# A change to a kernel

A Trainium2 kernel in raw Bass. Each change is traced through the code before it is run; then its result is given, and at the end why.

## The inputs

From the reference program:

~~~python
D_MODEL = 1024
BATCH = 1
SEQ = 512
DEPTH = 1
DEC_BATCH = 1
DEC_SEQ = 2048
PAST_LEN = 128
N_Q_HEADS = 8
N_KV_HEADS = 2
HEAD_DIM = 64
WINDOW = 128
ATTN_BLOCK = 128
GLA_HEADS = 4
GLA_HEAD_K = 64
GLA_HEAD_V = 128
GLA_GATE_RANK = 16
GLA_GATE_NORMALIZER = 16.0
GLA_CHUNK = 16
N_EXPERTS = 16
EXPERT_HIDDEN = 1024
CAPACITY_FACTOR = 2
NORM_EPS = 1e-6
ATTN_Q_WIDTH = N_Q_HEADS * HEAD_DIM
ATTN_KV_WIDTH = N_KV_HEADS * HEAD_DIM
GLA_KEY_WIDTH = GLA_HEADS * GLA_HEAD_K
GLA_VAL_WIDTH = GLA_HEADS * GLA_HEAD_V
IN_SPLITS = (ATTN_Q_WIDTH, ATTN_KV_WIDTH, ATTN_KV_WIDTH, GLA_KEY_WIDTH, GLA_KEY_WIDTH,
             GLA_VAL_WIDTH, GLA_VAL_WIDTH, GLA_GATE_RANK, GLA_GATE_RANK, D_MODEL, D_MODEL)
IN_WIDTH = (ATTN_Q_WIDTH + 2 * ATTN_KV_WIDTH + 2 * GLA_KEY_WIDTH + 2 * GLA_VAL_WIDTH
            + 2 * GLA_GATE_RANK + 2 * D_MODEL)
kernel_name = 'hybrid_swa_gla_ec_encoder'
~~~

The reference program's inputs, by name, type and shape:

~~~text
x_prompt: float32 [1, 512, 1024]
x_sample: float32 [1, 2048, 1024]
c_prompt: float32 [1, 1024]
c_sample: float32 [1, 1024]
w_ada: float32 [1, 1024, 6144]
b_ada: float32 [1, 6144]
norm_pre_mix: float32 [1, 1024]
norm_post_mix: float32 [1, 1024]
w_in: float32 [1, 1024, 4384]
attn_sink: float32 [1, 8]
gla_wa2_fwd: float32 [1, 16, 256]
gla_ba_fwd: float32 [1, 256]
gla_wa2_bwd: float32 [1, 16, 256]
gla_ba_bwd: float32 [1, 256]
gla_norm: float32 [1, 128]
w_branch_attn: float32 [1, 512, 1024]
w_branch_gla: float32 [1, 512, 1024]
w_out: float32 [1, 1024, 1024]
norm_pre_ffn: float32 [1, 1024]
norm_post_ffn: float32 [1, 1024]
w_router: float32 [1, 1024, 16]
w_gate_e: float32 [1, 16, 1024, 1024]
w_up_e: float32 [1, 16, 1024, 1024]
w_down_e: float32 [1, 16, 1024, 1024]
~~~

## The kernel

This version passes the check below. Parts that the changes do not touch are left out, as marked.

~~~python
from contextlib import ExitStack
import concourse.bass as bass
from concourse import mybir
from concourse.alu_op_type import AluOpType as ALU
ACT = mybir.ActivationFunctionType
AX = mybir.AxisListType.X
F32 = mybir.dt.float32
F32R = mybir.dt.float32r
BF16 = mybir.dt.bfloat16
I32 = mybir.dt.int32
U32 = mybir.dt.uint32
P = 128
D = 1024
KD = D // P
N_PROMPT, N_SAMPLE = 512, 2048
T = N_PROMPT + N_SAMPLE
BLK = 512
NB = T // BLK
TPB = BLK // P
# ... lines 20 to 27 left out
N_EXP, HID = 16, 1024
CAP_P, CAP_S = 2 * N_PROMPT // N_EXP, 2 * N_SAMPLE // N_EXP
CAP = CAP_P + CAP_S
WCH = 2048
# ... lines 32 to 37 left out
def wait(eng, sem, value):
    if isinstance(value, int) and value <= 0:
        return
    eng.wait_ge(sem, value)
# ... lines 42 to 47 left out
class Mem:
# ... lines 49 to 54 left out
    def sb(self, name, shape, dt=F32):
        return self.stack.enter_context(self.nc.sbuf_tensor(f"{self.name}_{name}", shape, dt))
    def ps(self, name, shape, dt=F32):
        return self.stack.enter_context(self.nc.psum_tensor(f"{self.name}_{name}", shape, dt))
    def sem(self, name):
        self.sems.append(self.held.enter_context(self.nc.semaphore(f"{self.name}_{name}")))
        return self.sems[-1]
def clear_spent(pool, K):
    if K.spent is not None:
        for sem in K.spent.sems:
# ... lines 65 to 68 left out
    K.spent = M
# ... lines 70 to 74 left out
    K.ident = K.sb("ident", [P, P])
    K.a1 = K.sb("a1", [P, NB, KD])
    K.b1 = K.sb("b1", [P, NB, KD])
    K.a2 = K.sb("a2", [P, 2, KD])
    K.b2 = K.sb("b2", [P, 2, KD])
    K.cS = K.sb("cS", [P, KD, 2])
    K.neghalf = K.sb("neghalf", [P, 32])
    K.carried = K.sem("wait_carried")
    K.spent = None
    K.w_raw = K.sb("w_raw", [P, 2, WCH])
    K.h_raw = K.sb("h_raw", [P, 3, 2, BLK])
    K.h0_stored = K.sem("h0_stored")
    K.pa_w, K.gla_w = [K.sem(f"pa_w{i}") for i in range(2)], [K.sem(f"gla_w{i}") for i in range(2)]
    K.gla_h = [K.sem(f"gla_h{i}") for i in range(3)]
    K.mix_w, K.mix_a = [K.sem(f"mix_w{i}") for i in range(2)], [K.sem(f"mix_a{i}") for i in range(2)]
def load_pa_w(sp, I, K, m):
    wv = I["w_in"][0].rearrange("(k p) n -> p k n", p=P)
    name, sem = CHUNKS[m % len(CHUNKS)], K.pa_w[m % 2]
# ... lines 93 to 127 left out
def load_mix_a(sp, K, S, b, i):
    o = S["oa" if i < 2 else "og"]
    src = o[2 * (i % 2):2 * (i % 2) + 2, :, b * BLK:(b + 1) * BLK].rearrange("c p n -> p c n")
    sp.dma_start(K.h_raw[:, i % 2], src).then_inc(K.mix_a[i % 2], 16)
def routing_memory(nc, K):
    K.gate1 = K.sb("gate1", [P, 2, D])
    K.logit = K.sb("logit", [P, NT, N_EXP])
    K.place = K.sb("place", [P, CAP_S], BF16)
    K.pos = K.sb("pos", [P, NT, N_EXP])
    K.vals = K.sb("vals", [P, NT, N_EXP, 5], BF16)
def phase_front(nc, K, I, S):
    CW, NCH = 256, 2 * D // 256
    with Mem(nc, "front") as M:
# ... lines 141 to 146 left out
        eye, pick = M.sb("eye", [P, 2, 4]), M.sb("pick", [P, 2])
# ... lines 148 to 156 left out
        s_c, s_small, s_x = M.sem("c_loaded"), M.sem("small_loaded"), M.sem("x_loaded")
# ... lines 158 to 160 left out
        s_sq, s_ms, s_rstd, s_xn = M.sem("squares"), M.sem("mean_square"), M.sem("rstd"), M.sem("x_normed")
        s_t, s_ha, s_hd = M.sem("transposed"), M.sem("h_even"), M.sem("h_odd")
        with nc.Block() as block:
            @block.sync
            def _(sp):
# ... lines 166 to 175 left out
                for i in range(4):
                    sp.wait_ge(s_ha, i + 1)
                    sp.wait_ge(s_hd, i + 1)
                    src = K.h_raw[:, i] if i < 3 else h67[:]
# ... lines 180 to 323 left out
def phase_proj_attn(nc, K, I, S):
# ... lines 325 to 333 left out
    with Mem(nc, "pa") as M:
        h_raw = K.h_raw
# ... lines 336 to 366 left out
        s_c, s_z = M.sem("consts_loaded"), M.sem("wa2_zeroed")
# ... lines 368 to 383 left out
        s_x, s_hst = [M.sem(f"x_loaded{i}") for i in range(2)], [K.sem(f"h_stored{i}") for i in range(2)]
        s_sq, s_ms, s_rstd, s_xn = M.sem("squares"), M.sem("mean_square"), M.sem("rstd"), M.sem("x_normed")
# ... lines 386 to 409 left out
        with nc.Block() as block:
            @block.sync
            def _(sp):
# ... lines 413 to 415 left out
                def load_x(i):
                    wait(sp, s_hst[i % 2], 16 * (i // 2))
                    sp.dma_start(x[:, i % 2], x_rows(i)).then_inc(s_x[i % 2], 16)
# ... lines 419 to 598 left out
            def _(dve):
# ... lines 600 to 663 left out
                def norm_x(i):
                    dve.wait_ge(s_rstd, i + 1)
                    dve.tensor_scalar(x[:, i % 2], x[:, i % 2], rstd[:, 0:1], None, ALU.mult).then_inc(s_xn, 1)
# ... lines 667 to 720 left out
            def _(pool):
# ... lines 722 to 737 left out
                def rms(i):
# ... lines 739 to 742 left out
                    pool.tensor_tensor(rstd[:, 0:1], rstd[:, 0:1], rstd[:, 1:2], ALU.add).then_inc(s_ms, 1)
# ... lines 744 to 803 left out
            def _(pe):
# ... lines 805 to 861 left out
                def turn_x(i, half):
                    n = UNIT_NO["turn", i, half]
                    bank_free(n)
                    pe.wait_ge(s_xn, i + 1)
# ... lines 866 to 939 left out
def phase_gla(nc, K, I, S):
# ... lines 941 to 948 left out
    WB, RING, SG = 3, 3, 4
    with Mem(nc, "gla") as M:
# ... lines 951 to 956 left out
        X = M.sb("X", [P, 2, 2, NLEV + 2, 2, P])
# ... lines 958 to 964 left out
        on = M.sb("on", [P, 2, 4, HV])
        og = M.sb("og", [P, 2, 4, P])
        gnorm = M.sb("gnorm", [P, 1])
        ip, it, xor = M.sb("ip", [P, P], I32), M.sb("it", [P, P], I32), M.sb("xor", [P, P], I32)
# ... lines 969 to 971 left out
        h_raw = K.h_raw
# ... lines 973 to 975 left out
        sg = M.sb("sg", [P, SG, BLK])
# ... lines 977 to 985 left out
        s_c, s_m, s_z = M.sem("consts_loaded"), M.sem("mask_step"), M.sem("zeroed")
# ... lines 987 to 1034 left out
        def split_h_hi(act, b, ks):
            for j in ks:
# ... lines 1037 to 1042 left out
                act.copy(h_hi[:, j], h_raw[:, i % RING, j % 2]).then_inc(d_hhi, 1)
        def split_h_lo(dve, b):
            for j in range(KD):
                i = 4 * b + j // 2
                dve.wait_ge(d_hhi, b * KD + j + 1)
                dve.tensor_tensor(h_lo[:, j], h_raw[:, i % RING, j % 2], h_hi[:, j].bitcast(F32), ALU.subtract).then_inc(d_hlo, 1)
        def ends_block(n):
            return n % 16 == 15 and n < N_U - 1
        with nc.Block() as block:
# ... lines 1052 to 1065 left out
            def _(sp):
# ... lines 1067 to 1110 left out
                with nc.allow_non_contiguous_dma(reason="a small vector onto partitions"):
                    sp.dma_start(gnorm[:], I["gla_norm"].rearrange("b p -> p b")).then_inc(s_c, 16)
# ... lines 1113 to 1119 left out
                for n in range(NBW):
# ... lines 1121 to 1126 left out
                    if n == 4:
                        for i in range(2):
                            sp.wait_ge(K.ada_stored[i], 512)
                        with nc.allow_non_contiguous_dma(reason="small vectors onto partitions"):
                            for g in range(2):
                                sp.dma_start(col[:, g].rearrange("p j k -> p (j k)"),
                                             S["ada"][g:g + 1, D:3 * D].rearrange("b (k p) -> p (b k)", p=P)).then_inc(s_col, 16)
                            sp.dma_start(bias2[:].rearrange("p j k -> p (j k)"),
                                         I["b_ada"][:, 3 * D:5 * D].rearrange("b (k p) -> p (b k)", p=P)).then_inc(s_col, 16)
# ... lines 1136 to 1168 left out
            def _(dve):
                def b_sums(n):
# ... lines 1171 to 1173 left out
                    dve.tensor_tensor_scan(B[:, u, 2:4].rearrange("p c n -> p (c n)"),
                                           keep[:, 2:4].rearrange("p c n -> p (c n)"),
                                           L[:, u, 2:4].rearrange("p c n -> p (c n)"), 0.0, ALU.mult, ALU.add).then_inc(b_B, 1)
# ... lines 1177 to 1205 left out
                def sums(t):
# ... lines 1207 to 1213 left out
                    dve.tensor_tensor_scan(B[:, u].rearrange("p c n -> p (c n)"), keep[:].rearrange("p c n -> p (c n)"),
                                           L[:, u].rearrange("p c n -> p (c n)"), 0.0, ALU.mult, ALU.add).then_inc(f_B, 1)
# ... lines 1216 to 1237 left out
                def norm(t):
# ... lines 1239 to 1241 left out
                    dve.tensor_tensor(on[:, u].rearrange("p (c f) n -> p f c n", f=2), p_o,
                                      rstd[:, u].unsqueeze(3).broadcast_to([P, 2, 2, HV]), ALU.mult).then_inc(f_on, 1)
# ... lines 1244 to 1251 left out
                def modulation():
                    dve.wait_ge(s_col, 64)
                    dve.tensor_tensor(col[:], col[:], bias2[:].unsqueeze(1).broadcast_to([P, 2, 2, KD]), ALU.add).then_inc(s_biased, 1)
# ... lines 1255 to 1303 left out
                dve.wait_ge(s_c, 16)
# ... lines 1305 to 1337 left out
            def _(act):
                def read_unit(n):
# ... lines 1340 to 1343 left out
                    act.copy(sg[:, n % SG], pd[n % 2][:]).then_inc(d_ev, 1)
# ... lines 1345 to 1417 left out
            def _(pool):
                def store_gate(n):
                    pool.wait_ge(d_ev, n + 1)
                    b, i = n // 16, n % 16
                    pool.dma_start(S["gate"][i][:, b * BLK:(b + 1) * BLK], sg[:, n % SG]).then_inc(d_st[n % SG], 16)
# ... lines 1423 to 1427 left out
                def times_k(t):
# ... lines 1429 to 1432 left out
                    pool.tensor_tensor(xk, xk, k[:, u].rearrange("p c n -> p (c n)").unsqueeze(1)
                                       .broadcast_to([P, KF + 1, 2 * P]), ALU.mult).then_inc(f_x, 1)
                def rms(t):
# ... lines 1436 to 1439 left out
                    pool.tensor_scalar(r, s2, 1.0 / HV, EPS, ALU.mult, ALU.add).then_inc(f_ms, 1)
# ... lines 1441 to 1589 left out
def phase_mix(nc, K, I, S):
    NM, NUB = 12, 24
    BANKS, RAW, WB = 5, 3, 3
    LAST = NB - 1
    with Mem(nc, "mix") as M:
        a_raw = K.h_raw
        a_hi, a_lo = M.sb("a_hi", [P, 8, BLK], F32R), M.sb("a_lo", [P, 8, BLK], F32R)
        w_third = M.sb("w_third", [P, WCH])
        w_raw = [K.w_raw[:, 0], K.w_raw[:, 1], w_third[:]]
        w_hi, w_lo = M.sb("w_hi", [P, WB, WCH], F32R), M.sb("w_lo", [P, WB, WCH], F32R)
        m_hi, m_lo = M.sb("m_hi", [P, KD, BLK], F32R), M.sb("m_lo", [P, KD, BLK], F32R)
        sg = M.sb("sg", [P, 2, 2, BLK])
        mix = M.sb("mix", [P, TPB, D])
# ... lines 1603 to 1617 stand in the diff
        s_half, s_u, s_ra, s_rd = M.sem("half_done"), M.sem("unit_done"), M.sem("unit_read_act"), M.sem("unit_read_dve")
        s_mg, s_mhi, s_mlo = M.sem("merged"), M.sem("merged_hi"), M.sem("merged_lo")
        s_q1, s_v1, s_r1 = M.sem("squares1"), M.sem("mean1"), M.sem("rstd1")
        s_x = [M.sem(f"x_loaded{i}") for i in range(2)]
        s_n, s_x1, s_q2, s_v2, s_r2 = M.sem("mix_normed"), M.sem("x1"), M.sem("squares2"), M.sem("mean2"), M.sem("rstd2")
        s_xn, s_t, s_te, s_l, s_le = M.sem("xn"), M.sem("turned"), M.sem("turned_read"), M.sem("logits"), M.sem("logits_kept")
        s_last = K.last_stored = K.sem("last_x1_stored")
        s_row, s_add, s_gate, s_g2 = M.sem("rows_spread"), M.sem("gate_biased"), M.sem("gate_made"), M.sem("gate2_stored")
        s_x1st, s_xnst = K.sem("x1_stored"), K.sem("xn_stored")
        K.x1_stored, K.xn_stored = s_x1st, s_xnst
        def width(m):
            return WCH if m % NM >= 8 else KD * P
        def group(b):
            return 0 if b == 0 else 1
# ... lines 1632 to 1636 left out
        def read(pe, u):
            v = u - BANKS
            if v < 0:
                return
            b, i = v // NUB, v % NUB
            if i < 16:
# ... lines 1643 to 1658 stand in the diff
                def load_w(g):
                    if g >= NB * NM:
                        return
                    wait(sp, s_wlo, g - RAW + 1)
                    load_mix_w(sp, I, g % NM, w_raw[g % RAW], s_w[g % RAW])
                def load_a(b, i):
                    wait(sp, s_alo, b * 4 + i - 1)
                    load_mix_a(sp, K, S, b, i)
                def load_gate(b, c):
                    g = b * KD + c
                    if g >= NB * KD:
                        return
                    wait(sp, s_mlo, g - 1)
# ... lines 1672 to 1685 stand in the diff
                load_a(0, 3)
                load_w(2)
                for i in range(4):
# ... lines 1689 to 1695 stand in the diff
                    for g in range(2):
                        sp.dma_start(gate[:, g], S["ada"][g:g + 1, 3 * n * D:(3 * n + 1) * D].broadcast_to([P, D])).then_inc(s_row, 16)
                    sp.dma_start(beside[:, 0], I["b_ada"][:, at:at + D].broadcast_to([P, D])).then_inc(s_row, 16)
                    sp.dma_start(beside[:, 1], I[("norm_post_mix", "norm_post_ffn")[n]].broadcast_to([P, D])).then_inc(s_row, 16)
                for b in range(NB):
                    for m in range(NM):
# ... lines 1702 to 1704 left out
                        if b == 0 and m == 8:
                            sp.wait_ge(s_gate, 4)
                            sp.dma_start(S["gate2"], mix[:, 0:2].rearrange("p g d -> p (g d)")).then_inc(s_g2, 16)
                        if b and m in (2, 4):
                            load_x(b - 1, (m + 2) // 2)
                        if 1 <= m < 7:
                            load_gate(b, m + 1)
                        if m >= 8 and b < LAST:
                            load_a(b + 1, m - 8)
                    load_gate(b + 1, 0)
# ... lines 1715 to 1724 stand in the diff
            def _(act):
                def split(g):
                    if g >= NB * NM:
# ... lines 1728 to 1730 left out
                    elif g >= WB:
# ... lines 1732 to 1740 left out
                def gate(g):
# ... lines 1742 to 1744 left out
                    act.activation(sg[:, g % 2], sg[:, g % 2], ACT.Sigmoid).then_inc(s_sg, 1)
                def evict(b, n, t):
                    u = b * NUB + 16 + 4 * n + t
                    act.wait_ge(s_u, u + 1)
                    if n == 0 and t == 0:
# ... lines 1750 to 1752 left out
                        wait(act, s_xn, b * TPB)
                        wait(act, s_t, b * TPB * 2)
                    act.copy(mix[:, t, n * 512:(n + 1) * 512], bank(u)[:]).then_inc(s_ra, 1)
# ... lines 1756 to 1766 stand in the diff
                def post_b(b, t):
                    for i in range(2):
                        act.wait_ge(s_t, (b * TPB + t) * 2 + i + 1)
                        if i == 0:
                            wait(act, s_l, b * TPB + t)
                        act.copy(xT[:, 4 * i:4 * i + 4], p_x[i][:]).then_inc(s_te, 1)
                def keep_hi(g):
# ... lines 1774 to 1776 left out
                    act.copy(m_hi[:, g % KD], sg[:, g % 2, 0]).then_inc(s_mhi, 1)
# ... lines 1778 to 1782 left out
                for b in range(NB):
                    for m in range(NM):
# ... lines 1785 to 1788 left out
                        if b and m in (1, 3, 5, 7):
                            post_a(b - 1, m // 2)
# ... lines 1791 to 1794 left out
                        if m >= 8 and b < LAST:
# ... lines 1796 to 1799 left out
                            for t in range(TPB):
                                evict(b, 0, t)
                        if m == 11:
# ... lines 1803 to 1810 stand in the diff
                def split(g):
                    if g >= NB * NM:
                        return
# ... lines 1814 to 1817 left out
                def split_a(b, i):
                    dve.wait_ge(s_ahi, b * 4 + i + 1)
                    dve.tensor_tensor(a_lo[:, 2 * i:2 * i + 2], a_raw[:, i % 2], a_hi[:, 2 * i:2 * i + 2].bitcast(F32),
                                      ALU.subtract).then_inc(s_alo, 1)
                def merge(b, c):
                    g = b * KD + c
                    dve.wait_ge(s_sg, g + 1)
                    for j in range(2):
                        u = b * NUB + 2 * c + j
                        dve.wait_ge(s_u, u + 1)
                        dve.tensor_tensor(sg[:, g % 2, j], sg[:, g % 2, j], bank(u)[:], ALU.mult).then_inc(s_rd, 1)
                    dve.wait_ge(s_rd, 2 * g + 2)
                    dve.tensor_tensor(sg[:, g % 2, 0], sg[:, g % 2, 0], sg[:, g % 2, 1], ALU.add).then_inc(s_mg, 1)
                def keep_lo(g):
                    dve.wait_ge(s_mhi, g + 1)
                    dve.tensor_tensor(m_lo[:, g % KD], sg[:, g % 2, 0], m_hi[:, g % KD].bitcast(F32),
                                      ALU.subtract).then_inc(s_mlo, 1)
                def scale_mix(b, t):
                    n = b * TPB + t
                    dve.wait_ge(s_r1, n + 1)
                    if n == 0:
                        dve.wait_ge(s_gate, 4)
                    dve.scalar_tensor_tensor(out=mix[:, t], in0=mix[:, t], scalar=r1[:, t:t + 1],
# ... lines 1841 to 1856 stand in the diff
                split(1)
                for b in range(NB):
                    for m in range(NM):
                        if 1 <= m <= 8:
# ... lines 1861 to 1895 stand in the diff
                    pool.tensor_scalar(r, ss, 1.0 / D, EPS, ALU.mult, ALU.add).then_inc(s_v, 1)
                    pool.wait_ge(s_v, n)
                    pool.tensor_tensor(r, r, K.neghalf[:, 0:1], ALU.pow).then_inc(s_o, 1)
                def rms1(b, t):
                    n = b * TPB + t
                    pool.wait_ge(s_q1, n + 1)
                    wait(pool, s_n, n - TPB + 1)
                    rms(ss1[:, t:t + 1], r1[:, t:t + 1], s_v1, s_r1, n + 1)
                def rms2(b, t):
                    n = b * TPB + t
                    pool.wait_ge(s_q2, n + 1)
                    wait(pool, s_xn, n - TPB + 1)
                    wait(pool, s_le, n - TPB + 1)
                    rms(ss2[:, t:t + 1], r2[:, t:t + 1], s_v2, s_r2, n + 1)
# ... lines 1910 to 1916 stand in the diff
                    pool.wait_ge(s_row, 64 * (n + 1))
                    for g in range(2):
                        pool.tensor_tensor(gate[:, g], gate[:, g], beside[:, 0], ALU.add).then_inc(s_add, 1)
# ... lines 1920 to 1922 left out
                for b in range(LAST):
                    for t in range(TPB):
                        rms1(b, t)
                    for t in range(TPB):
                        n = b * TPB + t
                        add_x(pool, b, t)
                        pool.wait_ge(s_x1, n + 1)
                        pool.dma_start(S["x1"][n * P:(n + 1) * P, :], mix[:, t]).then_inc(s_x1st, 16)
# ... lines 1931 to 1942 stand in the diff
                def turn_x1(b, t):
                    n = b * TPB + t
                    pe.wait_ge(s_x1, n + 1)
                    for i in range(2):
                        wait(pe, s_te, 2 * n - 1 + i)
                        for k in range(4 * i, 4 * i + 4):
                            ins = pe.transpose(p_x[i][:, k % 4], mix[:, t, k * P:(k + 1) * P], K.ident[:])
                        ins.then_inc(s_t, 1)
# ... lines 1951 to 1964 stand in the diff
                    for j in range(2):
                        u = b * NUB + 2 * c + j
                        read(pe, u)
                        for k in range(4 * j, 4 * j + 4):
                            if c == 0:
                                pe.wait_ge(s_alo, b * 4 + k // 2 + 1)
# ... lines 1971 to 1991 left out
                for b in range(NB):
                    for m in range(NM):
                        pe.wait_ge(s_wlo, b * NM + m + 1)
                        if b and m in (2, 4, 6, 8):
# ... lines 1996 to 2010 stand in the diff
    PT = N_PROMPT // P
    STEPS = 15
    NZ = 4
    with Mem(nc, "route") as M:
# ... lines 2015 to 2029 left out
        zero = M.sb("zero", [P, NZ * D])
        p_c, p_3 = M.ps("p_c", [P, GE]), M.ps("p_3", [P, 2, 3, N_EXP])
        p_w, p_t = M.ps("p_w", [P, NT, N_EXP]), M.ps("p_t", [P, NT, N_EXP])
        s_v, s_g, s_e, s_o = M.sem("vector_step"), M.sem("consts"), M.sem("exp_done"), M.sem("order")
        s_x, s_z, s_zst = M.sem("shifted"), M.sem("zeroed"), M.sem("y_zeroed")
# ... lines 2035 to 2038 left out
        with nc.Block() as block:
# ... lines 2040 to 2047 left out
            def _(pool):
                pool.memset(ones[:], 1.0)
                pool.memset(tri[:], 1.0)
                pool.memset(cap[:, 0:N_EXP], float(CAP_P))
# ... lines 2052 to 2067 left out
            def _(act):
                act.wait_ge(s_x, 1)
# ... lines 2070 to 2094 left out
            def _(dve):
# ... lines 2096 to 2101 left out
                dve.tensor_tensor(aff[:], K.logit[:], mx[:].unsqueeze(2).broadcast_to([P, NT, N_EXP]),
                                  ALU.subtract).then_inc(s_x, 1)
# ... lines 2104 to 2159 left out
                def within(ts, cs, n):
                    return dve.tensor_tensor(sel[:, ts], rank[:, ts], need[:, cs].unsqueeze(1).broadcast_to([P, n, N_EXP]),
# ... lines 2162 to 2164 left out
                link(dve.tensor_tensor(sel[:], sel[:], ge[:], ALU.add))
                dve.tensor_copy(ge[:], sel[:]).then_inc(s_ge, 1)
                ranks(1)
                link(dve.scalar_tensor_tensor(out=rank[:], in0=rank[:], scalar=1.0, in1=sel[:], op0=ALU.add, op1=ALU.mult))
                link(dve.tensor_scalar(K.pos[:], rank[:], -1.0, None, ALU.add))
        done(K, M)
N_KEPT = 12
def final_memory(nc, K):
    K.x1 = K.sb("x1", [P, N_KEPT, D])
    K.s_x1 = K.sem("x1_kept")
    K.s_gate2 = K.sem("gate2_kept")
def phase_experts(nc, K, I, S):
    NM, NF = 12, HID // P
    ROWS = [P, P, CAP_P]
    AT = [0, P, 2 * P]
    with Mem(nc, "moe") as M:
        w_raw = K.w_raw
        w_hi, w_lo = M.sb("w_hi", [P, 2, WCH], F32R), M.sb("w_lo", [P, 2, WCH], F32R)
        xs = K.h_raw[:].rearrange("p r k n -> p r (k n)")
        h2 = M.sb("h2", [P, KD, CAP])
        x_hi, x_lo = M.sb("x_hi", [P, KD, CAP], F32R), M.sb("x_lo", [P, KD, CAP], F32R)
        sg, hd = M.sb("sg", [P, 2, CAP]), M.sb("hd", [P, 2, CAP])
        h_hi, h_lo = M.sb("h_hi", [P, NF, CAP + CAP_P], F32R), M.sb("h_lo", [P, NF, CAP_S], F32R)
        ys = M.sb("ys", [P, 3, D])
        yp = M.sb("yp", [CAP_P, 512])
# ... lines 2190 to 2195 left out
        pg = [M.ps(f"pg{i}", [P, 512]) for i in range(4)]
        pd = [M.ps(f"pd{i}", [P, 512]) for i in range(3)]
        pr = M.ps("pr", [P, 3, 5])
        s_w, s_whi, s_wlo = [M.sem(f"w_loaded{i}") for i in range(2)], M.sem("w_hi"), M.sem("w_lo")
        s_oh, s_ls, s_lc, s_ix = M.sem("one_hot"), M.sem("list_sums"), M.sem("list_step"), M.sem("list_made")
        s_ic, s_g, s_t = M.sem("idx_copied"), M.sem("gathered"), M.sem("rows_turned")
        s_h2, s_xhi, s_xlo = M.sem("h2_made"), M.sem("x_hi"), M.sem("x_lo")
# ... lines 2203 to 2208 stand in the diff
            if m < 8:
                wait(eng, s_u, e * 16 + 2 * m + 2)
            elif m % 2 == 0:
                wait(eng, s_c, e * 2 + (m - 8) // 2 + 1)
            else:
                wait(eng, s_d, e * 6 + (m - 9) // 2 * 3 + 3)
        def is_exp(e, n):
            return isinstance(e, int) and e == n
        with nc.Block() as block:
            @block.sync
            def _(sp):
# ... lines 2220 to 2222 left out
                def body(e):
                    for m in range(NM):
                        wait(sp, s_wlo, e * NM + m - 1)
                        if m < 8:
                            src = (gate, up)[m % 2][e, :, :, m // 2 * 256:m // 2 * 256 + 256]
                            dst = w_raw[:, m % 2].rearrange("p (k n) -> p k n", n=256)
                        else:
                            h, g = (m - 8) // 2, m % 2
                            src = down[e, :, 4 * g:4 * g + 4, h * 512:h * 512 + 512]
                            dst = w_raw[:, m % 2].rearrange("p (k n) -> p k n", n=512)
                        sp.dma_start(dst, src).then_inc(s_w[m % 2], 16)
# ... lines 2234 to 2236 left out
                        if is_exp(e, N_EXP - 1) and m < N_KEPT:
                            sp.dma_start(K.x1[:, m], S["x1"][m * P:(m + 1) * P, :]).then_inc(K.s_x1, 16)
# ... lines 2239 to 2242 left out
            def _(pool):
                def gather(e):
# ... lines 2245 to 2254 left out
                    for r in range(3):
                        held(pool, K)
                        pool.indirect_dma_start(out=xs[0:ROWS[r], r], out_offset=None, in_=S["xn"],
                                                in_offset=bass.IndirectOffsetOnAxis(ap=ig[0:ROWS[r], r:r + 1], axis=0))\
                            .then_inc(s_g, 16)
                def scatter(e):
# ... lines 2261 to 2263 left out
                    pool.wait_ge(s_sic, e + 1)
                    for r in range(3):
                        pool.wait_ge(s_de, e * 6 + 3 + r + 1)
# ... lines 2267 to 2272 stand in the diff
                        gather(0)
                        clear_spent(pool, K)
                    if not is_exp(e, N_EXP - 1):
# ... lines 2276 to 2280 left out
            def _(act):
# ... lines 2282 to 2293 left out
                def body(e):
# ... lines 2295 to 2300 left out
                    for m in range(NM):
                        if m + 1 < NM:
                            split(e, m + 1)
                        elif not is_exp(e, N_EXP - 1):
                            split(e + 1, 0)
                        if m < 8:
                            for i in range(2):
                                f = e * NF + m // 2 * 2 + i
                                if m % 2 == 0:
                                    act.wait_ge(s_u, e * 16 + 2 * m + i + 1)
                                    wait(act, s_hd, f - 1)
                                    act.activation(sg[:, i], pg[i][:, 0:CAP], ACT.Sigmoid).then_inc(s_sg, 1)
# ... lines 2313 to 2316 left out
                        elif m % 2 == 1:
                            for r in range(3):
# ... lines 2319 to 2322 left out
                                if r == 2:
                                    act.copy(yp[:], pd[2][CAP_P:2 * CAP_P, :]).then_inc(s_yl, 1)
                                    act.wait_ge(s_yp, e * 2 + h + 1)
                                src = yp[:] if r == 2 else pd[r][:]
# ... lines 2327 to 2333 left out
            def _(dve):
# ... lines 2335 to 2345 left out
                def make_list(e):
                    dve.wait_ge(s_ls, e + 1)
                    dve.tensor_copy(lst[:, 0:2], pr[:, 0:2])
                    dve.tensor_copy(lst[0:CAP_P, 2], pr[0:CAP_P, 2]).then_inc(s_lc, 1)
                    dve.wait_ge(s_lc, 2 * e + 2)
                    dve.tensor_tensor(lf[:, :, 0], lst[:, :, 0], lst[:, :, 1], ALU.add)
                    dve.tensor_tensor(lf[:, :, 1], lst[:, :, 2], lst[:, :, 3], ALU.add).then_inc(s_lc, 1)
# ... lines 2353 to 2356 left out
                    dve.tensor_tensor(gv[:], lf[:, :, 1], lst[:, :, 4], ALU.add).then_inc(s_ix, 1)
                def rows(e, k):
# ... lines 2359 to 2362 left out
                    dve.tensor_scalar(h2[:, k, CAP_S:CAP], pg[k % 4][:, CAP_S:CAP], K.a2[:, 0, k:k + 1], K.b2[:, 0, k:k + 1],
                                      ALU.mult, ALU.add).then_inc(s_h2, 1)
# ... lines 2365 to 2370 left out
                def body(e):
# ... lines 2372 to 2380 left out
                    for m in range(NM):
# ... lines 2382 to 2385 left out
                        if m < 8 and m % 2 == 1:
                            for i in range(2):
# ... lines 2388 to 2390 left out
                                dve.tensor_tensor(sg[:, i], sg[:, i], pg[i][:, 0:CAP], ALU.mult).then_inc(s_t1, 1)
                                dve.wait_ge(s_t1, f + 1)
                                dve.wait_ge(s_u, e * 16 + 2 * m + i + 1)
                                dve.tensor_tensor(hd[:, i], sg[:, i], pg[2 + i][:, 0:CAP], ALU.mult).then_inc(s_hd, 1)
                            for i in range(2):
# ... lines 2396 to 2399 left out
                                dve.tensor_tensor(h_hi[:, n, CAP:CAP + CAP_P], hd[:, i, CAP_S:CAP],
                                                  h_hi[:, n, CAP_S:CAP].bitcast(F32), ALU.subtract).then_inc(s_hlo, 1)
                        if more:
                            if m in (0, 2):
                                one_hot(e + 1, range(10) if m == 0 else range(10, NT))
                            elif m == 4:
                                make_list(e + 1)
                            elif m in (8, 9):
                                for k in range(4):
                                    rows(e + 1, (m - 8) * 4 + k)
                            elif m == 10:
                                x_split(e + 1)
                        if m in (9, 11):
                            n = e * 2 + (m - 9) // 2
                            dve.wait_ge(s_yl, n + 1)
                            dve.tensor_tensor(yp[:], yp[:], pd[2][0:CAP_P, :], ALU.add).then_inc(s_yp, 1)
                peeled(dve, N_EXP, body)
            @block.tensor
            def _(pe):
                def sums(e):
# ... lines 2420 to 2426 left out
                    for t in range(N_PROMPT // P):
                        ins = pe.matmul(pr[0:CAP_P, 2], oh[:, t, 0:CAP_P], K.vals[:, t, bass.ds(e, 1), :].rearrange("p a n -> p (a n)"),
                                        start=t == 0, stop=t == N_PROMPT // P - 1)
                    ins.then_inc(s_ls, 1)
                def turn(e, ks):
                    pe.wait_ge(s_g, e * 48 + 48)
                    for k in ks:
                        if k < 4:
                            wait(pe, s_hd, e * NF)
# ... lines 2436 to 2447 stand in the diff
                        pe.wait_ge(s_wlo, e * NM + m + 1)
                        if m < 8:
                            for i in range(2):
                                f = m // 2 * 2 + i
                                bank = pg[2 * (m % 2) + i]
# ... lines 2453 to 2463 left out
                        else:
                            h, g = (m - 8) // 2, m % 2
                            for r in range(3):
                                if g == 0:
                                    wait(pe, s_de, e * 6 + h * 3 + r - 2)
                                rs = slice(AT[r], AT[r] + ROWS[r])
                                for k in range(4):
# ... lines 2471 to 2474 left out
                                    if r == 2:
                                        both = h_hi[:, f, CAP_S:CAP + CAP_P]
# ... lines 2477 to 2483 left out
                            if g == 0:
                                mm.then_inc(s_c, 1)
# ... lines 2486 to 2489 left out
def phase_final(nc, K, I, S, outs):
    NY, NO = 6, 4
    with Mem(nc, "fin") as M:
# ... lines 2493 to 2496 left out
        s_q, s_v, s_r, s_m, s_o = M.sem("squares"), M.sem("mean"), M.sem("rstd"), M.sem("normed"), M.sem("made")
        s_y, s_x = [M.sem(f"y_loaded{i}") for i in range(NY)], M.sem("x1_loaded")
        with nc.Block() as block:
# ... lines 2500 to 2505 left out
            def _(act):
                for t in range(NT):
                    if t < NT - N_KEPT:
                        n = N_KEPT + t
                        act.dma_start(x1[:, t], S["x1"][n * P:(n + 1) * P, :]).then_inc(s_x, 16)
# ... lines 2511 to 2519 left out
            def _(pool):
                for t in range(NT):
                    pool.wait_ge(s_q, t + 1)
                    pool.tensor_scalar(r[:, t:t + 1], ss[:, t:t + 1], 1.0 / D, EPS, ALU.mult, ALU.add).then_inc(s_v, 1)
                    pool.wait_ge(s_v, t + 1)
                    pool.tensor_tensor(r[:, t:t + 1], r[:, t:t + 1], K.neghalf[:, 0:1], ALU.pow).then_inc(s_r, 1)
# ... lines 2526 to 2532 left out
            def _(dve):
                dve.wait_ge(K.s_gate2, 16)
                dve.wait_ge(K.s_x1, 16 * N_KEPT)
                for t in range(NT):
                    dve.wait_ge(s_r, t + 1)
# ... lines 2538 to 2543 left out
                    else:
                        dve.wait_ge(s_x, 16 * (NT - N_KEPT))
                        kept = x1[:, t - N_KEPT]
                    dve.tensor_tensor(o[:, t % NO], o[:, t % NO], kept, ALU.add).then_inc(s_o, 1)
def encoder_layer(nc, *args):
    I = dict(zip(_INS, args))
# ... lines 2550 to 2552 left out
    S = {name: scratch(name, shape) for name, shape in (
        ("hT", [NB, P, KD * BLK]), ("gate2", [P, 2 * D]), ("ada", [2, 4 * D]),
        ("gq", [2, P, T]), ("gk", [2, P, T]), ("gv", [T, 4 * P]), ("gr", [4, P, T]),
        ("la", [4, P, T]), ("oa", [4, P, T]), ("og", [4, P, T]),
        ("gate", [2 * KD, P, T]),
        ("x1", [T, D]), ("xn", [T, D]), ("y", [T, D]))}
# ... lines 2559 to 2590 left out
~~~

## The check

Each version is built for the chip and then run in the instruction-level simulator with its race detector on. The run must end, and the outputs must be finite and agree with the reference within bounds. A version can fail by a data race, a semaphore race, a deadlock, NaN or inf, wrong values, a read of memory that it has not written, or a refusal by the build. The simulator fills memory that was never written with NaN and refuses most reads of bytes that still belong to an earlier tile.

## Change 1, to the kernel above

~~~diff
--- before.py
+++ after.py
@@ -1603,15 +1603,18 @@
         x = M.sb("x", [P, 2, D])
         xn = M.sb("xn", [P, D])
         xT = M.sb("xT", [P, KD, P])
-        wr, wra = M.sb("wr", [P, KD, N_EXP]), M.sb("wra", [P, 2, KD, N_EXP])
+        wr, wra = K.pos[:, 9:17], M.sb("wra", [P, 2, KD, 32])
+        l4, pick = K.pos[:, 0:8].rearrange("p t e -> p (t e)"), K.pos[:, 8]
         rb = M.sb("rb", [P, 2, N_EXP])
         ss1, r1 = M.sb("ss1", [P, TPB]), M.sb("r1", [P, TPB])
         ss2, r2 = M.sb("ss2", [P, TPB]), M.sb("r2", [P, TPB])
         junk = M.sb("junk", [P, D], BF16)
         pu = [M.ps(f"pu{i}", [P, BLK]) for i in range(BANKS)]
         p_x = [M.ps(f"p_x{i}", [P, 4, P]) for i in range(2)]
-        p_l = M.ps("p_l", [P, N_EXP])
+        p_r = M.ps("p_r", [P, P + N_EXP])
+        p_4, p_l = p_r[:, 0:P], p_r[:, P:P + N_EXP]
         s_c, s_r = M.sem("router_loaded"), M.sem("router_step")
+        s_l4, s_lb, s_lr, s_pick = M.sem("parts_kept"), M.sem("parts_summed"), M.sem("sums_kept"), M.sem("router_padded")
         s_a, s_ahi, s_alo = K.mix_a, M.sem("a_hi"), M.sem("a_lo")
         s_w, s_whi, s_wlo = K.mix_w + [M.sem("w_loaded2")], M.sem("w_hi"), M.sem("w_lo")
         s_g, s_sg = [M.sem(f"gate_loaded{i}") for i in range(2)], M.sem("gate")
@@ -1643,16 +1646,25 @@
                 pe.wait_ge(s_rd, b * 16 + i + 1)
             else:
                 pe.wait_ge(s_ra, b * 8 + i - 16 + 1)
+        def x_of(b, t):
+            if b == LAST and t >= 2:
+                return K.h_raw[:, 2 if t == 2 else 0].rearrange("p c n -> p (c n)")
+            return x[:, t % 2]
+        def xn_of(b, t):
+            if b == LAST and t:
+                return w_third[:, 0:D] if t == 3 else sg[:, t - 1].rearrange("p j n -> p (j n)")
+            return xn[:]
         def add_x(eng, b, t):
             n = b * TPB + t
             eng.wait_ge(s_n, n + 1)
             eng.wait_ge(s_x[t % 2], (b * 2 + t // 2) * 16 + 16)
-            eng.tensor_tensor(mix[:, t], mix[:, t], x[:, t % 2], ALU.add).then_inc(s_x1, 1)
+            eng.tensor_tensor(mix[:, t], mix[:, t], x_of(b, t), ALU.add).then_inc(s_x1, 1)
         def norm_x(eng, b, t):
             n = b * TPB + t
             eng.wait_ge(s_r2, n + 1)
-            wait(eng, s_xnst, n * 16)
-            eng.tensor_scalar(xn[:], mix[:, t], r2[:, t:t + 1], None, ALU.mult).then_inc(s_xn, 1)
+            if b < LAST or t == 0:
+                wait(eng, s_xnst, n * 16)
+            eng.tensor_scalar(xn_of(b, t), mix[:, t], r2[:, t:t + 1], None, ALU.mult).then_inc(s_xn, 1)
         with nc.Block() as block:
             @block.sync
             def _(sp):
@@ -1672,14 +1684,17 @@
                     sp.dma_start(sg[:, g % 2], S["gate"][2 * c:2 * c + 2, :, b * BLK:(b + 1) * BLK].rearrange("c p n -> p c n"))\
                         .then_inc(s_g[g % 2], 16)
                 def load_x(b, t):
-                    wait(sp, s_x1, b * TPB + t - 1)
+                    if b < LAST or t < 2:
+                        wait(sp, s_x1, b * TPB + t - 1)
+                    elif t == 3:
+                        sp.wait_ge(s_alo, NB * 4)
                     if b == 0:
                         sp.wait_ge(s_gate, 2)
                         src = I["x_prompt"][0][t * P:(t + 1) * P, :]
                     else:
                         at = (b - 1) * BLK + t * P
                         src = I["x_sample"][0][at:at + P, :]
-                    sp.dma_start(x[:, t % 2], src).then_inc(s_x[t % 2], 16)
+                    sp.dma_start(x_of(b, t), src).then_inc(s_x[t % 2], 16)
                 for u in range(2):
                     sp.wait_ge(K.og_stored[u], 8 * NT)
                 load_a(0, 2)
@@ -1689,7 +1704,7 @@
                     sp.wait_ge(K.gate_stored[i], 4 * 16 * NB)
                 load_gate(0, 0)
                 load_gate(0, 1)
-                sp.dma_start(wr[:], I["w_router"][0].rearrange("(k p) n -> p k n", p=P)).then_inc(s_c, 16)
+                sp.dma_start(wr, I["w_router"][0].rearrange("(k p) n -> p k n", p=P)).then_inc(s_c, 16)
                 def load_rows(n):
                     gate, beside = (K.gate1, x) if n == 0 else (mix, mix[:, 2:4])
                     at = (2 + 3 * n) * D
@@ -1715,10 +1730,10 @@
                     load_gate(b + 1, 1)
                     load_x(b, 0)
                     load_x(b, 1)
+                load_x(LAST, 2)
+                load_x(LAST, 3)
                 for t in range(TPB):
                     n = LAST * TPB + t
-                    if t >= 2:
-                        load_x(LAST, t)
                     sp.wait_ge(s_x1, n + 1)
                     sp.dma_start(S["x1"][n * P:(n + 1) * P, :], mix[:, t]).then_inc(s_last, 16)
             @block.scalar
@@ -1756,11 +1771,13 @@
                 def squares(b, t):
                     act.wait_ge(s_ra, b * 8 + 5 + t)
                     wait(act, s_q1, b * TPB + t)
+                    if b == LAST and t == 3:
+                        act.wait_ge(s_q2, LAST * TPB + 1)
                     wait(act, s_r1, (b - 1) * TPB + t + 1)
                     act.activation(junk[:], mix[:, t], ACT.Square, accum_out=ss1[:, t:t + 1]).then_inc(s_q1, 1)
                 def post_a(b, t):
                     act.wait_ge(s_x1, b * TPB + t + 1)
-                    wait(act, s_q1, b * TPB + TPB)
+                    wait(act, s_q1, b * TPB + (3 if b == LAST and t == 0 else TPB))
                     wait(act, s_q2, b * TPB + t)
                     wait(act, s_r2, (b - 1) * TPB + t + 1)
                     act.activation(junk[:], mix[:, t], ACT.Square, accum_out=ss2[:, t:t + 1]).then_inc(s_q2, 1)
@@ -1803,8 +1820,11 @@
                             for t in range(TPB):
                                 evict(b, 1, t)
                                 squares(b, t)
+                                if b == LAST and t == 2:
+                                    post_a(LAST, 0)
                 for t in range(TPB):
-                    post_a(LAST, t)
+                    if t:
+                        post_a(LAST, t)
                     post_b(LAST, t)
             @block.vector
             def _(dve):
@@ -1841,16 +1861,25 @@
                                              in1=K.gate1[:, group(b)], op0=ALU.mult, op1=ALU.mult).then_inc(s_n, 1)
                 def keep_logits(b, t):
                     n = b * TPB + t
+                    dve.wait_ge(s_lr, n + 1)
+                    dve.wait_ge(s_r2, n + 1)
+                    dve.scalar_tensor_tensor(out=K.logit[:, n], in0=K.logit[:, n], scalar=r2[:, t:t + 1], in1=rb[:, group(b)],
+                                             op0=ALU.mult, op1=ALU.add).then_inc(s_le, 1)
+                def keep_parts(b, t):
+                    n = b * TPB + t
                     dve.wait_ge(s_l, n + 1)
-                    dve.wait_ge(s_r2, n + 1)
-                    dve.scalar_tensor_tensor(out=K.logit[:, n], in0=p_l[:], scalar=r2[:, t:t + 1], in1=rb[:, group(b)],
-                                             op0=ALU.mult, op1=ALU.add).then_inc(s_le, 1)
+                    wait(dve, s_lb, n)
+                    dve.tensor_copy(l4, p_4).then_inc(s_l4, 1)
+                def keep_sums(b, t):
+                    n = b * TPB + t
+                    dve.wait_ge(s_lb, n + 1)
+                    dve.tensor_copy(K.logit[:, n], p_l).then_inc(s_lr, 1)
                 def turn_bias(g):
                     wait(dve, s_r, 3 * g)
                     dve.tensor_copy(xT[:], K.b2[:, g].unsqueeze(2).broadcast_to([P, KD, P])).then_inc(s_r, 1)
                 def keep_bias(g):
                     dve.wait_ge(s_r, 3 * g + 2)
-                    dve.tensor_copy(rb[:, g], p_l[:]).then_inc(s_r, 1)
+                    dve.tensor_copy(rb[:, g], p_l).then_inc(s_r, 1)
                 split(0)
                 for i in range(4):
                     split_a(0, i)
@@ -1861,35 +1890,42 @@
                             keep_lo(b * KD + m - 1)
                         split(b * NM + m + 2)
                         if b == 0 and m == 1:
+                            dve.tensor_reduce(pick, K.ident[:].rearrange("p (j i) -> p i j", j=4)[:, 0:N_EXP], AX, ALU.add)
+                            dve.memset(wra[:], 0.0).then_inc(s_pick, 1)
+                            dve.wait_ge(s_pick, 1)
                             dve.wait_ge(s_c, 16)
                             for g in range(2):
-                                dve.tensor_tensor(wra[:, g], wr[:], K.a2[:, g].unsqueeze(2).broadcast_to([P, KD, N_EXP]),
+                                dve.tensor_tensor(wra[:, g, :, 0:N_EXP], wr, K.a2[:, g].unsqueeze(2).broadcast_to([P, KD, N_EXP]),
                                                   ALU.mult)
                             turn_bias(0)
-                        if b == 0 and m == 3:
+                        if b == 0 and m == 4:
                             keep_bias(0)
                             turn_bias(1)
-                        if b == 0 and m == 5:
+                        if b == 0 and m == 7:
                             keep_bias(1)
                         if b and m % 2 == 0 and m < 8:
                             scale_mix(b - 1, m // 2)
+                        if b and m in (3, 5, 7, 9):
+                            keep_parts(b - 1, (m - 3) // 2)
                         if b and m in (4, 6, 8, 10):
-                            keep_logits(b - 1, m // 2 - 2)
+                            keep_sums(b - 1, m // 2 - 2)
+                        if b and m in (6, 8, 10, 11):
+                            keep_logits(b - 1, m // 2 - 3 if m < 11 else 3)
                         if m < 8:
                             merge(b, m)
                         elif b < LAST:
                             split_a(b + 1, m - 8)
-                scale_mix(LAST, 0)
-                add_x(dve, LAST, 0)
-                for t in range(1, TPB):
+                for t in range(TPB):
                     scale_mix(LAST, t)
                     add_x(dve, LAST, t)
-                    norm_x(dve, LAST, t - 1)
-                    if t >= 2:
-                        keep_logits(LAST, t - 2)
-                norm_x(dve, LAST, TPB - 1)
-                keep_logits(LAST, TPB - 2)
-                keep_logits(LAST, TPB - 1)
+                for t in range(TPB):
+                    keep_parts(LAST, t)
+                    keep_sums(LAST, t)
+                    if t < 3:
+                        norm_x(dve, LAST, t)
+                for t in range(TPB):
+                    keep_logits(LAST, t)
+                norm_x(dve, LAST, 3)
             @block.gpsimd
             def _(pool):
                 def rms(ss, r, s_v, s_o, n):
@@ -1910,7 +1946,7 @@
                 def store_xn(b, t):
                     n = b * TPB + t
                     pool.wait_ge(s_xn, n + 1)
-                    pool.dma_start(S["xn"][n * P:(n + 1) * P, :], xn[:]).then_inc(s_xnst, 16)
+                    pool.dma_start(S["xn"][n * P:(n + 1) * P, :], xn_of(b, t)).then_inc(s_xnst, 16)
                 clear_spent(pool, K)
                 for n in range(2):
                     gate, beside = (K.gate1, x) if n == 0 else (mix, mix[:, 2:4])
@@ -1931,12 +1967,13 @@
                         rms2(b, t)
                         norm_x(pool, b, t)
                         store_xn(b, t)
-                rms1(LAST, 0)
-                rms1(LAST, 1)
                 for t in range(TPB):
-                    rms2(LAST, t)
-                    if t + 2 < TPB:
-                        rms1(LAST, t + 2)
+                    rms1(LAST, t)
+                    if t >= 2:
+                        rms2(LAST, t - 2)
+                rms2(LAST, 2)
+                rms2(LAST, 3)
+                for t in range(TPB):
                     store_xn(LAST, t)
             @block.tensor
             def _(pe):
@@ -1951,14 +1988,20 @@
                 def logits(b, t):
                     n = b * TPB + t
                     pe.wait_ge(s_te, 2 * n + 2)
-                    wait(pe, s_le, n)
+                    wait(pe, s_lr, n)
+                    if n == 0:
+                        pe.wait_ge(s_r, 6)
                     for k in range(KD):
-                        ins = pe.matmul(p_l[:], xT[:, k], wra[:, group(b), k], start=k == 0, stop=k == KD - 1)
+                        ins = pe.matmul(p_4[k % 4 * 32:k % 4 * 32 + 32], wra[:, group(b), k], xT[:, k], start=k < 4, stop=k >= 4)
                     ins.then_inc(s_l, 1)
+                def logit_sum(b, t):
+                    n = b * TPB + t
+                    pe.wait_ge(s_l4, n + 1)
+                    pe.matmul(p_l, l4, pick, start=True, stop=True).then_inc(s_lb, 1)
                 def router_bias(g):
                     pe.wait_ge(s_r, 3 * g + 1)
                     for k in range(KD):
-                        ins = pe.matmul(p_l[:], xT[:, k], wr[:, k], start=k == 0, stop=k == KD - 1)
+                        ins = pe.matmul(p_l, xT[:, k], wr[:, k], start=k == 0, stop=k == KD - 1)
                     ins.then_inc(s_r, 1)
                 def branches(b, c):
                     s = (b * NM + c) % WB
@@ -1996,15 +2039,20 @@
                             turn_x1(b - 1, m // 2 - 1)
                         if b and m in (3, 5, 7, 9):
                             logits(b - 1, (m - 3) // 2)
-                        if b == 0 and m in (2, 4):
-                            router_bias(m // 2 - 1)
+                        if b and m in (4, 6, 8, 10):
+                            logit_sum(b - 1, m // 2 - 2)
+                        if b == 0 and m in (3, 6):
+                            router_bias(m // 3 - 1)
                         if m < 8:
                             branches(b, m)
                         else:
                             out(b, (m - 8) // 2, m % 2)
                 for t in range(TPB):
                     turn_x1(LAST, t)
+                    if t:
+                        logit_sum(LAST, t - 1)
                     logits(LAST, t)
+                logit_sum(LAST, TPB - 1)
         done(K, M)
 def phase_route(nc, K, I, S):
     GE = 2 * N_EXP
@@ -2203,6 +2251,7 @@
         s_u, s_sg, s_t1, s_hd = M.sem("unit_done"), M.sem("sigmoid"), M.sem("silu"), M.sem("hidden")
         s_hhi, s_hlo, s_d, s_de = M.sem("hidden_hi"), M.sem("hidden_lo"), M.sem("down_done"), M.sem("down_read")
         s_c = M.sem("down_first_half")
+        s_rest = M.sem("unused_rows_zero")
         s_yl, s_yp = M.sem("prompt_low"), M.sem("prompt_sum")
         s_sic, s_sc, s_gn = M.sem("scatter_idx"), M.sem("scattered"), M.sem("g_now")
         def chunk_done(eng, e, m):
@@ -2267,6 +2316,8 @@
                         held(pool, K)
                         pool.indirect_dma_start(out=S["y"], out_offset=bass.IndirectOffsetOnAxis(ap=isc[0:ROWS[r], r:r + 1], axis=0),
                                                 in_=ys[0:ROWS[r], r], in_offset=None, compute_op=ALU.add).then_inc(s_sc, 16)
+                pool.memset(xs[CAP_P:P, 2], 0.0).then_inc(s_rest, 1)
+                pool.wait_ge(s_rest, 1)
                 def body(e):
                     if is_exp(e, 0):
                         pool.wait_ge(K.xn_stored, 16 * NT)
@@ -2436,12 +2487,12 @@
                         else:
                             pe.wait_ge(s_h2, e * KD + k - 3)
                         for r in range(3):
-                            ins = pe.transpose(pg[k % 4][:, AT[r]:AT[r] + ROWS[r]], xs[0:ROWS[r], r, k * P:(k + 1) * P],
-                                               K.ident[0:ROWS[r], 0:ROWS[r]])
+                            ins = pe.transpose(pg[k % 4][:, AT[r]:AT[r] + P], xs[:, r, k * P:(k + 1) * P], K.ident[:])
                         ins.then_inc(s_t, 1)
                 def body(e):
                     if is_exp(e, 0):
                         sums(0)
+                        pe.wait_ge(s_rest, 1)
                         turn(0, range(KD))
                     for m in range(NM):
                         s = m % 2
~~~

### Trace

1. Inventory, in diff order.
- `wr`, `l4` and `pick` become views of `K.pos`. `wra` widens to 32 columns.
- `p_r` [P,144] holds `p_4` and `p_l` in one bank. Four semaphores are new.
- `x_of`/`xn_of` redirect the last block to `K.h_raw` slots 2 and 0, to `sg`, and to `w_third`.
- `add_x`, `norm_x`, `load_x` use them, the last two with altered waits. The `wr` load changes its operand.
- SP issues `load_x(LAST, 2)` and `(LAST, 3)` before the loop that waits on `s_x1`.
- ACT runs `post_a(LAST, 0)` between squares 2 and 3.
- DVE gets `keep_parts`, `keep_sums`, a later `keep_logits`, and a new tail. Pool gets a new tail.
- PE gets column-tiled `logits`, `logit_sum`, and shifted `router_bias`.
- Experts: `s_rest`, a memset of `xs[CAP_P:P, 2]`, and full 128-row transposes.

2. Shapes of the router. `K.pos` is [P,20,16]. Rows 0:8 give 128 columns, row 8 gives 16, rows 9:17 give [8,16]; nothing overlaps. `pick` sums the identity over j in "(j i)" with j=4 and i=32, so pick[p,i]=1 where p%32==i, i below 16. The matmul `p_l, l4, pick` therefore adds the four quadrant parts per token. `wra[:, g, k]` is [128,32] and `xT[:, k]` is [128,128], so the output is [32,128] at partitions 0, 32, 64 or 96, which are legal column tiles. Padding columns are zeroed before `pe` uses them: the memset increments `s_pick`, DVE waits on it, and PE waits `s_r` 6 at n=0.

3. Do the four open groups in one bank clear each other? `start=k < 4` fires once per quadrant, k=4..7 accumulate. The Trainium skill's PSUM page says the clear covers the bank times the written quadrants, so each group clears only its own quadrant. `logit_sum` clears all four quadrants, but only after `s_l4`, when the parts have been read.

4. Can PE and DVE meet in that bank? For n: logits wait `s_lr` n, parts are read after `s_l` n+1, the sum is written after `s_l4` n+1, and it is read after `s_lb` n+1. Next logits wait `s_lr` n+1. This is strictly alternating. The bias steps are chained by `s_r`, values 1 to 6, ending before logits 0. Banks: 5 + 2 + 1 = 8, as before.

5. Middle block order, b=1. PE runs logits 0 at m=3, sum 0 at m=4; DVE keeps parts at m=3 and sums at m=4, final logits at m=6, after pool's `rms2` for token tile 0. The last set is parts at m=9, sums at m=10, logits at m=11. DVE issues `split(b * NM + m + 2)` before each blocking step, so PE's `s_wlo` is supplied. `l4` is overwritten only after `s_lb` n. No cycle appears in the printed lines.

6. Tail order, LAST=4, n=16..19. ACT's squares 3 waits `s_q2` 17, produced by `post_a(LAST,0)`, which waits `s_x1` 17 and `s_q1` 19. Pool does rms1 0, 1, 2, then rms2 0, then rms1 3. DVE needs `s_r1` 17 for its first scale and reaches `s_x1` 17 without square 3. PE does turn, sum of t-1, logits; DVE does parts then sums per t. All these advance, so no deadlock.

7. Redirected xn buffers. `xn_of(4,1)` and `(4,2)` are `sg` halves 0 and 1. Their last readers are keep_hi/keep_lo of g=38 and 39; DVE waits `s_mhi` before its own last read. `w_third` last held chunk 59 (59%3=2), which DVE's own split consumed behind ACT's. All gate and weight loads past the end return. `pool.wait_ge(K.xn_stored, 16 * NT)` guards the gather. Whether route tiles reach `w_third`, 32 KiB into the phase, lies in omitted lines.

8. Redirected x buffers. `a_raw` uses only slots 0 and 1, so slot 2 is idle in mix. Slot 0 was last loaded for i=2 of block 4; `sp.wait_ge(s_alo, NB * 4)` waits for all 20 splits. So the bytes are protected. What about the semaphores that report the loads?

9. `load_x` ends in `.then_inc(s_x[t % 2], 16)`. For t=0 and t=2 that is `s_x[0]`. Eight earlier loads leave it at 128.
- SP waits `s_x1` 15 and issues `load_x(4,0)` on `s_x[0]`.
- SP waits `s_x1` 16 and issues `load_x(4,1)` on `s_x[1]`.
- `load_x(4,2)` has b==LAST and t==2, so neither branch waits. It goes out on `s_x[0]`.
- `load_x(4,3)` waits only `s_alo` 20, which says nothing about x, then goes out on `s_x[1]`.

`add_x(dve, 4, 0)` waits `s_x[0]` at (8+0)*16+16=144. The intended source is load (4,0), raising 128 to 144, while load (4,2) takes it to 160.

10. Does anything force load (4,0) to land before (4,2) increments? Formerly SP's waits for `s_x1` 17 and 18 ahead of load 2 did, since `s_x1` 17 comes from the add that had itself waited for 144. Load 2 now goes out ahead of both, and no `s_x` wait exists on SP. Both copies come from one queue, but the DMA page says completion is not FIFO per issuing engine, and warns that two DMAs in flight sharing a semaphore can fill a wait with the later one's engine increments. So 144 can be met by a mixture, with `x[:, 0]` partly unlanded. The same holds for `s_x[1]`: `add_x(dve, 4, 1)` waits 144 with loads (4,1) and (4,3) both pending.

11. Could an earlier wait on DVE help? `s_n` 17 depends on gate, mix and `s_r1`, none tied to x loads. It remains unordered. This semaphore is waited on at an intermediate value.

12. Experts. Slot 2 rows 64..127 are zeroed by Pool on partitions 64:128, and PE waits `s_rest` 1 before turning. Gathers rewrite only rows 0:64 of slot 2. Output columns 256:384 fit the 512-column bank; readers stop at 320. This part holds.

13. Weighing. Arithmetic, bank use, buffer reuse and progress hold on the printed lines. The fault to be expected is at the last block's x loads: two unfinished DMAs increment `s_x[0]`, and likewise `s_x[1]`, while DVE waits for an intermediate 144. A race detector should report this as a wait that different increments can meet, ahead of any value comparison. The associated unordered read of `x` is the second reading of the same fault.

Verdict before the run: it fails with a semaphore race (chance of passing: 10 in 100).

### Result

The version failed with a semaphore race.

~~~text
SemaphoreRace: DVE (I-18607) waits for semaphore $193 mix_x_loaded0 >= 144, which can be met by SP (I-17144) (incremented it to 144) and also by SP (I-17147) (incremented it to 160): on hardware the wait may pass after either.
~~~

## Trying a fix

Steps 9 and 10 found it. The message's DVE wait for `mix_x_loaded0` at 144 is `add_x(dve, LAST, 0)`; SP's increment to 144 belongs to `load_x(LAST, 0)`, that to 160 to `load_x(LAST, 2)`. Loads 1 and 3 make the same slip on `s_x[1]`, so both pairs need ordering.

~~~diff
--- before.py
+++ after.py
@@ -1687,6 +1687,8 @@
                     if b < LAST or t < 2:
                         wait(sp, s_x1, b * TPB + t - 1)
-                    elif t == 3:
-                        sp.wait_ge(s_alo, NB * 4)
+                    else:
+                        sp.wait_ge(s_x[t % 2], b * 2 * 16 + 16)
+                        if t == 3:
+                            sp.wait_ge(s_alo, NB * 4)
                     if b == 0:
                         sp.wait_ge(s_gate, 2)
~~~

SP now waits for 144 on the same `s_x` before it issues load 2 or 3, so their increments are ordered after those that the `add_x` waits count. The first loads land without anything later on SP, so no cycle arises, and neither late load waits for `s_x1` 17 or 18. No tile or semaphore is added. A hidden fault could still show in the experts' wider transposes. Chance of passing: 85 in 100.

The patched version passed the check.

The pass confirms that the two added waits remove the race on both `s_x` semaphores; the patched version was not run on a chip. The patch cures the fault: a late load is issued only once the earlier load on its semaphore has landed. It gives up the overlap within each pair, 0 with 2 and 1 with 3, and load 3 also queues behind load 2's wait. The hoist above the `s_x1` loop stays. The code shows no third place to mend.

## Why change 1 failed

The deciding rule is from the Trainium skill's DMA page: completion is not FIFO per issuing engine, and two unfinished DMAs on one semaphore can fill a wait with each other's increments. It reports stale partitions on trn2 in such a case, so a chip could add unlanded `x[:, 0]`; this kernel was not run there. Before the change, SP's last loop had already waited for `s_x1` 18 before it issued load 2 and for 19 before load 3, so `wait(sp, s_x1, b * TPB + t - 1)`, at 17 and 18, was already met; the hoist above that loop and the removal of this wait together took the order away.

The trace in hindsight. The verdict before the run was right, by the true cause. Steps 9 and 10 decided it, and their counts hold.

Step 5 is false where it says "DVE issues `split(b * NM + m + 2)` before each blocking step": for m from 1 to 8 `keep_lo(b * KD + m - 1)` comes first and waits `s_mhi` for b*8+m. Its conclusion of no cycle stands, since the patched version passes.

In the simulator that version also shows no fault in the column tiling, the tail order and the padded expert transposes of steps 3, 6 and 12, nor in any reuse of the bytes of `w_third` by the route phase; whether there is such a reuse, step 7 left to omitted lines, and it stays open here.

To carry over. When a wait before a load is removed, for instance because its destination buffer has moved, check whether that wait also ordered the increments of its DMA semaphore. Recount every wait on that semaphore that stands below its final total: each increment that the wait does not count must be ordered after the wait, or after the increments that it counts.
